# Transformer layer with three gated token mixers, SwiGLU and final norm

A Trainium2 kernel in Tile, and a series of changes to it. Each change is traced through the code, then its result is given.

The kernel runs one stream of matmul groups over units of two weight blocks: `run` fetches weights by DMA into `raw`, `cut` splits them into high and low parts, and `multiply` accumulates three products per block in PSUM banks of tag `acc`. Each group's `after` consumes its accumulators on the scalar and vector engines. Attention, pooling and the transposes of group results are generators that `beside` files under a clock value, and `step_side` advances at most one of them after each unit, so their instructions are interleaved with the matmul stream. Large activations share 14 buffers of tag `slot`, temporaries share `wk`, `t3`, `m` and `st`, and the eight PSUM banks are divided among `acc`, `tp` and `s`. Tracked dependencies between tile accesses in code order, together with the slots of each tag, order the engines.

## The inputs

The reference program's inputs, by name, type and shape:

~~~text
x: float32 [1, 256, 2048]
norm_mix: float32 [1, 2048]
norm_ffn: float32 [1, 2048]
w_in: float32 [1, 2048, 13312]
w_pool: float32 [1, 4, 256, 256]
pool_scale: float32 [1, 1024]
w_br_a: float32 [1, 1024, 2048]
w_br_b: float32 [1, 1024, 2048]
w_br_c: float32 [1, 1024, 2048]
w_out: float32 [1, 2048, 2048]
w_gate: float32 [1, 2048, 5632]
w_up: float32 [1, 2048, 5632]
w_down: float32 [1, 5632, 2048]
rel_bias: float32 [8, 32]
norm_final: float32 [2048]
~~~

## The kernel

This version passes the check below.

~~~python
from contextlib import ExitStack
import numpy as np
import concourse.bass as bass
import concourse.tile as tile
from concourse import mybir
from concourse._compat import with_exitstack
from concourse.masks import make_identity
F32 = mybir.dt.float32
F32R = mybir.dt.float32r
AF = mybir.ActivationFunctionType
OP = mybir.AluOpType
AX = mybir.AxisListType
P = 128
D_MODEL = 2048
SEQ = 256
HEAD_DIM = 128
HEADS = 8
WIDTH = HEADS * HEAD_DIM
POOL_WINDOWS = (2, 4, 8, 16)
POOL_GROUP = 256
D_FF = 5632
REL_BUCKETS = 32
REL_MAX_EXACT = 16
REL_MAX_DIST = 2048
EPS = 1e-6
NEG = -1e30
NT = SEQ // P
KT = D_MODEL // P
CH = 512
PARTS = ((0, 6), (6, 11))
def bucket_spans():
    n = np.arange(SEQ)
    nf = np.maximum(n, 1).astype(np.float32)
    large = REL_MAX_EXACT + (
        np.log(nf / REL_MAX_EXACT) / np.float32(np.log(REL_MAX_DIST / REL_MAX_EXACT))
        * (REL_BUCKETS - REL_MAX_EXACT)
    ).astype(np.int32)
    b = np.where(n < REL_MAX_EXACT, n, np.minimum(large, REL_BUCKETS - 1))
    return [(int(v), int(n[b == v].min()), int(n[b == v].max())) for v in np.unique(b)]
@with_exitstack
def trunk(ctx: ExitStack, tc: tile.TileContext, x, norm_mix, norm_ffn, w_in, w_pool, pool_scale,
          w_br_a, w_br_b, w_br_c, w_out, w_gate, w_up, w_down, rel_bias, norm_final, out):
    nc = tc.nc
    x, out = x[0], out[0]
    w_in, w_pool, w_out = w_in[0], w_pool[0], w_out[0]
    w_br = (w_br_a[0], w_br_b[0], w_br_c[0])
    w_gate, w_up, w_down = w_gate[0], w_up[0], w_down[0]
    const = ctx.enter_context(tc.tile_pool(name="const", bufs=1))
    slots = ctx.enter_context(tc.tile_pool(name="slots", bufs=14))
    wpool = ctx.enter_context(tc.tile_pool(name="wpool", bufs=4))
    work = ctx.enter_context(tc.tile_pool(name="work", bufs=2))
    psum = ctx.enter_context(tc.tile_pool(name="psum", bufs=4, space=bass.MemoryType.PSUM))
    dram = ctx.enter_context(tc.tile_pool(name="dram", bufs=1, space=bass.MemoryType.DRAM))
    ctx.enter_context(tc.manual_schedule())
    uid = [0]
    def name(s):
        uid[0] += 1
        return f"{s}_{uid[0]}"
    def slot(shape, dt=F32):
        return slots.tile([P] + shape, dt, tag="slot", name=name("slot"))
    def wk():
        return work.tile([P, CH], F32, tag="wk", name=name("wk"), bufs=8)
    def t3():
        return work.tile([P, 768], F32, tag="t3", name=name("t3"), bufs=4)
    def bank(tag, bufs):
        return psum.tile([P, CH], F32, tag=tag, name=name(tag), bufs=bufs)
    def tp():
        return bank("tp", 2)
    def f32(ap):
        return ap.bitcast(F32)
    def cols(n):
        return slice(n * CH, (n + 1) * CH)
    def toks(t):
        return slice(t * P, (t + 1) * P)
    def split(hi, lo, src, scale=None):
        if scale is None:
            nc.scalar.activation(hi, src, AF.Copy)
            nc.vector.tensor_tensor(lo, src, f32(hi), OP.subtract)
        else:
            nc.scalar.activation(hi, src, AF.Copy, scale=scale)
            nc.vector.scalar_tensor_tensor(lo, src, scale, f32(hi), OP.mult, OP.subtract)
    def branch():
        return slot([HEADS, SEQ], F32R), slot([HEADS, SEQ], F32R)
    class Halves:
        def __init__(self, n=KT):
            self.hi = [slot([8, SEQ], F32R) for _ in range(n // 8)]
            self.lo = [slot([8, SEQ], F32R) for _ in range(n // 8)]
        def __call__(self, kt):
            return self.hi[kt // 8][:, kt % 8, :], self.lo[kt // 8][:, kt % 8, :]
    xt = [slot([D_MODEL]) for _ in range(NT)]
    def load_x(c):
        for t in range(NT):
            nc.sync.dma_start(xt[t][:, cols(c)], x[toks(t), cols(c)])
    load_x(0)
    nrows = const.tile([40, P], F32, name="nrows")
    nc.scalar.dma_start(nrows[0:16], norm_mix[0].rearrange("(k p) -> k p", p=P))
    nc.scalar.dma_start(nrows[16:32], norm_ffn[0].rearrange("(k p) -> k p", p=P))
    nc.scalar.dma_start(nrows[32:40], pool_scale[0].rearrange("(k p) -> k p", p=P))
    rel = const.tile([HEADS, REL_BUCKETS], F32, name="rel")
    nc.scalar.dma_start(rel, rel_bias)
    ident = const.tile([P, P], F32, name="ident")
    make_identity(nc, ident)
    ncols = const.tile([P, 40], F32, name="ncols")
    pt = tp()
    nc.tensor.transpose(pt[:, :40], nrows, ident[:40, :40])
    nc.vector.tensor_copy(ncols, pt[:, :40])
    def rstd_of(a):
        nc.vector.tensor_reduce(a[:, 4:5], a[:, 0:4], AX.X, OP.add)
        nc.vector.tensor_scalar(a[:, 5:6], a[:, 4:5], 1.0 / D_MODEL, EPS, OP.mult, OP.add)
        nc.scalar.activation(a[:, 6:7], a[:, 5:6], AF.Sqrt)
        r = a[:, 7:8]
        nc.vector.reciprocal(r, a[:, 6:7])
        nc.vector.scalar_tensor_tensor(a[:, 8:9], r, r, a[:, 5:6], OP.mult, OP.mult)
        nc.vector.tensor_scalar(a[:, 8:9], a[:, 8:9], -0.5, 1.5, OP.mult, OP.add)
        nc.vector.tensor_mul(a[:, 9:10], r, a[:, 8:9])
    def stat(tag):
        return [const.tile([P, 10], F32, name=name(tag)) for _ in range(NT)]
    def square_sum(dst, src):
        nc.scalar.activation(wk(), src, AF.Square, accum_out=dst)
    def transposed(dst, srcs, scale=None):
        pt = tp()
        for t in range(NT):
            nc.tensor.transpose(pt[:, toks(t)], srcs[t], ident)
        split(*dst, pt[:, :SEQ], scale)
    st1, st2, st3 = stat("st1"), stat("st2"), stat("st3")
    rstd1 = [st1[t][:, 9:10] for t in range(NT)]
    rstd2 = [st2[t][:, 9:10] for t in range(NT)]
    rstd3 = [st3[t][:, 9:10] for t in range(NT)]
    qscale = [const.tile([P, 1], F32, name=name("qs")) for _ in range(NT)]
    xT = Halves()
    def prepare_x(kt):
        transposed(xT(kt), [xt[t][:, kt * P:(kt + 1) * P] for t in range(NT)], ncols[:, kt:kt + 1])
    side = []
    clock = [0]
    def beside(gen, after=1, lag=2):
        side.append([clock[0] + after, lag, gen])
    def step_side():
        for e in side:
            if e[0] <= clock[0]:
                side.remove(e)
                try:
                    next(e[2])
                    e[0] = clock[0] + e[1]
                    side.append(e)
                except StopIteration:
                    pass
                return True
        return False
    def finish_side():
        while side:
            clock[0] += 1
            step_side()
    class Group:
        def __init__(self, lhs, kts, w, row0, col0, after, before=None, whole=None, staggered=False):
            self.lhs, self.kts, self.w, self.row0, self.col0 = lhs, list(kts), w, row0, col0
            self.after, self.before, self.staggered = after, before, staggered
            self.raw, self.cut = {}, {}
    def fetch(g, i, parts=1):
        if i % 4:
            return
        m = 4
        raw = wpool.tile([P, m, CH], F32, tag="raw", name=name("raw"), bufs=3)
        r = g.row0 + i * P
        for p in range(parts):
            k = m // parts
            src = g.w[r + p * k * P:r + (p + 1) * k * P, g.col0:g.col0 + CH]
            nc.sync.dma_start(raw[:, p * k:(p + 1) * k, :], src.rearrange("(j p) c -> p j c", p=P))
        g.raw[i], g.raw[i + 2] = raw[:, 0:2, :], raw[:, 2:4, :]
    def cut(g, i):
        whi = wpool.tile([P, 2, CH], F32R, tag="whi", name=name("whi"))
        wlo = wpool.tile([P, 2, CH], F32R, tag="wlo", name=name("wlo"))
        split(whi, wlo, g.raw.pop(i))
        g.cut[i] = whi, wlo
    def multiply(g, i, ts=range(NT)):
        whi, wlo = g.cut[i]
        n = len(g.kts)
        if i == 0 and 0 in ts:
            g.acc = [bank("acc", 4) for _ in range(NT)]
        lhs = g.lhs()
        for j in range(2):
            hi, lo = lhs(g.kts[i + j])
            for t in ts:
                nc.tensor.matmul(g.acc[t], hi[:, toks(t)], whi[:, j, :], start=i + j == 0, stop=False)
                nc.tensor.matmul(g.acc[t], lo[:, toks(t)], whi[:, j, :], start=False, stop=False)
        for j in range(2):
            hi, lo = lhs(g.kts[i + j])
            for t in ts:
                nc.tensor.matmul(g.acc[t], hi[:, toks(t)], wlo[:, j, :], start=False, stop=i + j == n - 1)
    def run(groups, startup):
        units = [(g, i) for g in groups for i in range(0, len(g.kts), 2)]
        done = {"fetch": 0, "cut": 0}
        def advance(what, upto):
            while done[what] < min(upto, len(units)):
                u = done[what]
                if what == "fetch":
                    if u in (2, 4, 6):
                        load_x(u // 2)
                    fetch(*units[u], parts=2 if u < 2 else 1)
                else:
                    if u < KT // 2:
                        prepare_x(2 * u)
                        prepare_x(2 * u + 1)
                    cut(*units[u])
                done[what] += 1
        j = 0
        while j < len(units):
            lead = 2 if j < KT // 2 - 2 else 4
            advance("fetch", j + lead + (4 if j else 2))
            advance("cut", j + lead)
            g, i = units[j]
            if i == 0 and g.before:
                g.before()
            if g.staggered and len(g.kts) - i == 8:
                for t in range(NT):
                    for k in range(4):
                        multiply(g, i + 2 * k, [t])
                    g.after(g.acc, t)
                return
            multiply(g, i)
            if j in startup:
                startup[j]()
            if i + 2 == len(g.kts):
                g.after(g.acc)
            clock[0] += 1
            step_side()
            j += 1
    def proj_in(col, after, before=None):
        return Group(lambda: xT, range(KT), w_in, 0, col, after, before)
    live = {}
    def heads_T(key, base, c, scales):
        def before():
            if c == 0:
                live[key] = slot([HEADS, SEQ])
        def turn(ys):
            for t in range(NT):
                pt = tp()
                for j in range(4):
                    nc.tensor.transpose(pt[:, j * P:(j + 1) * P], ys[t][:, j * P:(j + 1) * P], ident)
                nc.vector.tensor_copy(live[key][:, 4 * c:4 * c + 4, toks(t)], pt.rearrange("p (h s) -> p h s", h=4))
                if t == 0:
                    yield
        def after(acc):
            ys = [wk() for _ in range(NT)]
            for t in range(NT):
                nc.scalar.activation(ys[t], acc[t], AF.Copy, scale=scales[t])
            beside(turn(ys), lag=1)
        return proj_in(base + c * CH, after, before)
    def tokens(key, base, c, then=None):
        def before():
            if c == 0:
                live[key] = slot([NT, WIDTH])
        def after(acc):
            for t in range(NT):
                nc.scalar.activation(live[key][:, t, cols(c)], acc[t], AF.Copy, scale=rstd1[t])
            if then:
                then()
        return proj_in(base + c * CH, after, before)
    def qkv(s, base, then):
        return ([heads_T("q" + s, base, c, qscale) for c in range(2)]
                + [heads_T("k" + s, base + WIDTH, c, rstd1) for c in range(2)]
                + [tokens("v" + s, base + 2 * WIDTH, c, then if c else None) for c in range(2)])
    def weighted_values(y, hp, v, pA, pB):
        py = tp().rearrange("p (h s) -> p h s", h=2)
        for i in range(2):
            h = 2 * hp + i
            s = slice(h * HEAD_DIM, (h + 1) * HEAD_DIM)
            nc.tensor.matmul(py[:, i, :], v[:, 0, s], pA[i], start=True, stop=False)
            nc.tensor.matmul(py[:, i, P:], v[:, 1, s], pB[i], start=False, stop=True)
        split(y[0][:, 2 * hp:2 * hp + 2, :], y[1][:, 2 * hp:2 * hp + 2, :], py)
    def bias_rows():
        ext = const.tile([HEADS, 384], F32, name="ext")
        nc.gpsimd.memset(ext, NEG)
        for b, lo, hi in bucket_spans():
            nc.gpsimd.tensor_copy(ext[:, SEQ - 1 - hi:SEQ - lo],
                                  rel[:, b:b + 1].to_broadcast([HEADS, hi - lo + 1]))
        ext_d = dram.tile([HEADS, 384], F32, name="ext_d")
        nc.gpsimd.dma_start(ext_d, ext)
        flipped = slot([HEADS, SEQ])
        nc.gpsimd.dma_start(flipped, bass.AP(tensor=ext_d.tensor, offset=ext_d.offset,
                                             ap=[[1, P], [384, HEADS], [1, SEQ]]))
        swap = const.tile([P, P], F32, name="swap")
        nc.gpsimd.memset(swap, 0.0)
        nc.gpsimd.affine_select(out=swap, in_=swap, pattern=[[1, P]], base=-(P - 1), channel_multiplier=1,
                                compare_op=OP.not_equal, fill=1.0)
        return flipped, swap
    def make_bias(flipped, swap):
        live["bias"] = bias = slot([HEADS, SEQ])
        for hp in range(HEADS // 2):
            pt = tp()
            nc.tensor.matmul(pt, swap, flipped[:, 2 * hp:2 * hp + 2, :].rearrange("p h c -> p (h c)"),
                             start=True, stop=True)
            nc.vector.tensor_copy(bias[:, 2 * hp:2 * hp + 2, :], pt.rearrange("p (h c) -> p h c", h=2))
            yield
    def block_attention(hp):
        qT, kT, v, bias, y = (live[k] for k in ("qa", "ka", "va", "bias", "ya"))
        s1 = bank("s", 2).rearrange("p (h c) -> p h c", h=2)
        s0 = bank("s", 2)[:, :SEQ].rearrange("p (h c) -> p h c", h=2)
        for i in range(2):
            h = 2 * hp + i
            nc.tensor.matmul(s1[:, i, :], qT[:, h, P:], kT[:, h, :], start=True, stop=True)
            nc.tensor.matmul(s0[:, i, :], qT[:, h, :P], kT[:, h, :P], start=True, stop=True)
        hs = slice(2 * hp, 2 * hp + 2)
        pr = t3().rearrange("p (h c) -> p h c", h=2)
        nc.vector.tensor_tensor(pr[:, :, :SEQ], s1, bias[:, hs, :], OP.add)
        nc.vector.tensor_tensor(pr[:, :, SEQ:], s0, bias[:, hs, P:], OP.add)
        st = work.tile([P, 3, 4], F32, tag="st", name=name("st"), bufs=4)
        nc.vector.tensor_reduce(st[:, 0, 0:2], pr[:, :, :SEQ], AX.X, OP.max, negate=True)
        nc.vector.tensor_reduce(st[:, 0, 2:4], pr[:, :, SEQ:], AX.X, OP.max, negate=True)
        parts = [(j + i, pr[:, i, sl]) for j, sl in ((0, slice(0, SEQ)), (2, slice(SEQ, 384))) for i in range(2)]
        for j, p in parts:
            nc.scalar.activation(p, p, AF.Exp, bias=st[:, 0, j:j + 1], accum_out=st[:, 1, j:j + 1])
        yield
        nc.vector.reciprocal(st[:, 2, :], st[:, 1, :])
        for j, p in parts:
            nc.vector.tensor_scalar(p, p, st[:, 2, j:j + 1], None, OP.mult)
        yield
        pA, pB = [], []
        for i in range(2):
            pt = bank("s", 2)
            nc.tensor.transpose(pt[:, 0:P], pr[:, i, SEQ:384], ident)
            nc.tensor.transpose(pt[:, P:2 * P], pr[:, i, 0:P], ident)
            nc.tensor.transpose(pt[:, 2 * P:384], pr[:, i, P:2 * P], ident)
            nc.vector.tensor_copy(pr[:, i, :], pt[:, :384])
            pA.append(pr[:, i, :SEQ])
            pB.append(pr[:, i, SEQ:])
        yield
        weighted_values(y, hp, v, pA, pB)
    tri = const.tile([P, P], F32, name="tri")
    full = const.tile([P, P], F32, name="full")
    def stick_constants():
        nc.gpsimd.memset(tri, -1.0)
        nc.gpsimd.affine_select(out=tri, in_=tri, pattern=[[-1, P]], base=0, channel_multiplier=1,
                                compare_op=OP.is_ge, fill=0.0)
        nc.gpsimd.memset(full, -1.0)
    def strictly_before(ap):
        nc.gpsimd.affine_select(out=ap, in_=ap, pattern=[[0, 2], [1, P]], base=0, channel_multiplier=-1,
                                compare_op=OP.is_gt, fill=0.0)
    def stick_attention(hp):
        qT, kT, v, y = (live[k] for k in ("qc", "kc", "vc", "yc"))
        zA = bank("s", 2)
        zB = bank("s", 2)[:, :SEQ]
        zAh = zA.rearrange("p (h t) -> p h t", h=2)
        zBh = zB.rearrange("p (h t) -> p h t", h=2)
        for i in range(2):
            h = 2 * hp + i
            nc.tensor.matmul(zAh[:, i, :], kT[:, h, :P], qT[:, h, :], start=i == 0, stop=False,
                             skip_group_check=True)
            nc.tensor.matmul(zBh[:, i, :], kT[:, h, P:], qT[:, h, P:], start=i == 0, stop=False,
                             skip_group_check=True)
        e = t3()
        eA = e[:, :CH].rearrange("p (h t) -> p h t", h=2)
        eB = e[:, CH:].rearrange("p (h t) -> p h t", h=2)
        nc.scalar.activation(e[:, :CH], zA, AF.Abs)
        nc.scalar.activation(e[:, CH:], zB, AF.Abs)
        nc.scalar.activation(e, e, AF.Exp, scale=-1.0)
        nc.scalar.activation(e, e, AF.Ln, bias=1.0)
        yield
        nc.vector.scalar_tensor_tensor(e[:, :CH], zA, 0.0, e[:, :CH], OP.max, OP.add)
        nc.vector.scalar_tensor_tensor(e[:, CH:], zB, 0.0, e[:, CH:], OP.max, OP.add)
        strictly_before(eA[:, :, :P])
        strictly_before(eB)
        yield
        for i in range(2):
            nc.tensor.matmul(zAh[:, i, :], tri, eA[:, i, :], start=False, stop=False, skip_group_check=True)
            nc.tensor.matmul(zAh[:, i, P:], full, eB[:, i, :], start=False, stop=i == 1, skip_group_check=True)
            nc.tensor.matmul(zBh[:, i, :], tri, eB[:, i, :], start=False, stop=i == 1, skip_group_check=True)
        nc.scalar.activation(e[:, :CH], zA, AF.Exp)
        nc.scalar.activation(e[:, CH:], zB, AF.Exp)
        strictly_before(eA[:, :, :P])
        strictly_before(eB)
        yield
        weighted_values(y, hp, v, [eA[:, i, :] for i in range(2)], [eB[:, i, :] for i in range(2)])
    def all_stick():
        for hp in range(HEADS // 2):
            yield from stick_attention(hp)
    def window_matrices():
        first, then, bands, at = [], [], slot([D_MODEL]), 0
        for w in POOL_WINDOWS:
            for many, n in ((first, P + 16), (then, P)):
                b = bands[:, at:at + n]
                at += n
                nc.gpsimd.memset(b, 1.0 / w)
                if many is first:
                    for s in range(w - 1):
                        nc.gpsimd.memset(b[:, s:s + 1], 1.0 / (s + 1))
                nc.gpsimd.affine_select(out=b, in_=b, pattern=[[1, n]], base=0, channel_multiplier=-1,
                                        compare_op=OP.is_ge, fill=0.0)
                nc.gpsimd.affine_select(out=b, in_=b, pattern=[[-1, n]], base=w - 1, channel_multiplier=1,
                                        compare_op=OP.is_ge, fill=0.0)
                nc.gpsimd.tensor_tensor(b[:, :P], b[:, :P], ident, OP.subtract)
                many.append(b)
        live["first"], live["then"] = first, then
    def pooling():
        live["yb"] = y = branch()
        u, first, then = live["u"], live["first"], live["then"]
        pT = slot([HEADS, SEQ])
        wp = slot([8, POOL_GROUP])
        nc.sync.dma_start(wp, w_pool.rearrange("g (k p) d -> p (g k) d", p=P))
        for c2 in range(4):
            ps = tp().rearrange("p (h s) -> p h s", h=2)
            for i in range(2):
                c = 2 * c2 + i
                s = slice(c * P, (c + 1) * P)
                nc.tensor.matmul(ps[:, i, :P + 16], u[:, 0, s], first[c2], start=True, stop=False,
                                 skip_group_check=True)
                nc.tensor.matmul(ps[:, i, P:], u[:, 1, s], then[c2], start=False, stop=True,
                                 skip_group_check=True)
            nc.vector.tensor_copy(pT[:, 2 * c2:2 * c2 + 2, :], ps)
            yield
        for g in range(4):
            ps = tp().rearrange("p (h s) -> p h s", h=2)
            for i in range(2):
                for k in range(2):
                    nc.tensor.matmul(ps[:, i, :], wp[:, 2 * g + k, i * P:(i + 1) * P], pT[:, 2 * g + k, :],
                                     start=k == 0, stop=k == 1)
            for i in range(2):
                c = 2 * g + i
                split(y[0][:, c, :], y[1][:, c, :], ps[:, i, :], ncols[:, 32 + c:33 + c])
            yield
    def start_block():
        live["ya"] = branch()
        for hp in range(HEADS // 2):
            beside(block_attention(hp), after=1 + hp, lag=3)
    def start_pooling():
        beside(pooling(), lag=1)
    def start_stick():
        live["yc"] = branch()
        beside(all_stick(), lag=1)
    mT, h, hT = [], [], []
    gates, m = {}, {}
    def gate(n, b):
        def after(acc):
            gates[b] = g = [wk() for _ in range(NT)]
            for t in range(NT):
                nc.scalar.activation(g[t], acc[t], AF.Sigmoid, scale=rstd1[t])
        return proj_in(7 * WIDTH + b * D_MODEL + n * CH, after)
    def br(n, b):
        key = ("ya", "yb", "yc")[b]
        def lhs():
            y = live[key]
            return lambda kt: (y[0][:, kt, :], y[1][:, kt, :])
        def before():
            if n == 0:
                finish_side()
                if b == 0:
                    mT.append(Halves())
        def turn(m):
            for j in range(4):
                transposed(mT[0](4 * n + j), [m[t][:, j * P:(j + 1) * P] for t in range(NT)])
                if j % 2:
                    yield
        def after(acc):
            for t in range(NT):
                g = gates[b][t]
                if b == 0:
                    m[t] = work.tile([P, CH], F32, tag="m", name=name("m"), bufs=2)
                    nc.vector.tensor_mul(m[t], acc[t], g)
                else:
                    nc.vector.tensor_mul(g, acc[t], g)
                    nc.vector.tensor_add(m[t], m[t], g)
            if b == 2:
                beside(turn(dict(m)), lag=1)
        return Group(lhs, range(HEADS), w_br[b], 0, n * CH, after, before)
    def output(n):
        xr = []
        def before():
            if n == 0:
                h.extend(slot([D_MODEL]) for _ in range(NT))
                hT.append(Halves())
            for t in range(NT):
                xr.append(wk())
                nc.sync.dma_start(xr[t], x[toks(t), cols(n)])
        def turn():
            for j in range(4):
                kt = 4 * n + j
                transposed(hT[0](kt), [h[t][:, kt * P:(kt + 1) * P] for t in range(NT)], ncols[:, 16 + kt:17 + kt])
                if j % 2:
                    yield
        def after(acc):
            for t in range(NT):
                nc.vector.tensor_add(h[t][:, cols(n)], acc[t], xr[t])
                square_sum(st2[t][:, n:n + 1], h[t][:, cols(n)])
            beside(turn(), lag=1)
            if n == 3:
                for t in range(NT):
                    rstd_of(st2[t])
        return Group(lambda: mT[0], range(KT), w_out, 0, n * CH, after, before)
    act, sg = {}, {}
    gf = []
    def load_gf():
        gf.append(slot([D_MODEL]))
        nc.sync.dma_start(gf[0], bass.AP(tensor=norm_final.tensor, offset=norm_final.offset,
                                         ap=[[0, P], [1, D_MODEL]]))
    def ff_gate(f):
        def after(acc):
            for t in range(NT):
                sg[t] = wk()
                nc.scalar.activation(sg[t], acc[t], AF.Silu, scale=rstd2[t])
        return Group(lambda: hT[0], range(KT), w_gate, 0, f * CH, after)
    def ff_up(f):
        def turn(a):
            for j in range(4):
                transposed((act[f][:, j, :], act[f][:, 4 + j, :]), [a[t][:, j * P:(j + 1) * P] for t in range(NT)])
                if j % 2:
                    yield
        def after(acc):
            act[f] = slot([8, SEQ], F32R)
            for t in range(NT):
                nc.vector.scalar_tensor_tensor(sg[t], acc[t], rstd2[t], sg[t], OP.mult, OP.mult)
            beside(turn(dict(sg)), lag=1)
        return Group(lambda: hT[0], range(KT), w_up, 0, f * CH, after)
    def down(part, n):
        f0, f1 = PARTS[part]
        last = part == len(PARTS) - 1
        cs = cols(n)
        def lhs():
            return lambda kt: (act[kt // 4][:, kt % 4, :], act[kt // 4][:, 4 + kt % 4, :])
        def before():
            if part == 0 and n == 0:
                load_gf()
        def after(acc, *t):
            for t in t or range(NT):
                nc.vector.tensor_add(h[t][:, cs], acc[t], h[t][:, cs])
                if last:
                    square_sum(st3[t][:, n:n + 1], h[t][:, cs])
                    if n < 3:
                        nc.vector.tensor_mul(h[t][:, cs], h[t][:, cs], gf[0][:, cs])
                    else:
                        final_norm(t)
        return Group(lhs, range(4 * f0, 4 * f1), w_down, f0 * CH, n * CH, after, before, staggered=last and n == 3)
    def final_norm(t):
        rstd_of(st3[t])
        r = rstd3[t]
        for n in (3, 1, 2, 0):
            hn = h[t][:, cols(n)]
            if n == 3:
                nc.vector.scalar_tensor_tensor(hn, hn, r, gf[0][:, cols(n)], OP.mult, OP.mult)
            elif n == 0:
                nc.vector.tensor_scalar(hn, hn, r, None, OP.mult)
            else:
                nc.scalar.activation(hn, hn, AF.Copy, scale=r)
            nc.sync.dma_start(out[toks(t), cols(n)], hn)
    groups = qkv("a", 0, start_block)
    groups += [tokens("u", 3 * WIDTH, c, start_pooling if c else None) for c in range(2)]
    groups += qkv("c", 4 * WIDTH, start_stick)
    for n in range(D_MODEL // CH):
        groups += [gate(n, b) for b in range(3)] + [br(n, b) for b in range(3)]
    groups += [output(n) for n in range(D_MODEL // CH)]
    for part, (f0, f1) in enumerate(PARTS):
        for f in range(f0, f1):
            groups += [ff_gate(f), ff_up(f)]
        groups += [down(part, n) for n in range(D_MODEL // CH)]
    def first_norm():
        for t in range(NT):
            rstd_of(st1[t])
            nc.vector.tensor_scalar(qscale[t], rstd1[t], HEAD_DIM ** -0.5, None, OP.mult)
    def squares(c):
        for t in range(NT):
            square_sum(st1[t][:, c:c + 1], xt[t][:, cols(c)])
        if c == 3:
            first_norm()
    startup = {c + 3: (lambda c=c: squares(c)) for c in range(4)}
    flipped, swap = bias_rows()
    stick_constants()
    beside(make_bias(flipped, swap), after=10, lag=2)
    beside((window_matrices() for _ in range(1)), after=14)
    run(groups, startup)
_INS = ["x", "norm_mix", "norm_ffn", "w_in", "w_pool", "pool_scale", "w_br_a", "w_br_b", "w_br_c",
        "w_out", "w_gate", "w_up", "w_down", "rel_bias", "norm_final"]
_OUTS = [((1, SEQ, D_MODEL), "float32")]
def kernel(**inputs):
    import concourse.bacc as bacc
    from concourse.bass_utils import run_bass_kernel_spmd
    nc = bacc.Bacc("TRN2", target_bir_lowering=False, num_devices=1)
    arrays, args = {}, []
    for n in _INS:
        a = np.ascontiguousarray(inputs[n])
        arrays[f"in_{n}_dram"] = a
        args.append(nc.dram_tensor(f"in_{n}_dram", a.shape, mybir.dt.from_np(a.dtype), kind="ExternalInput").ap())
    for i, (shape, dtype) in enumerate(_OUTS):
        dt = mybir.dt.from_np(np.dtype(dtype))
        args.append(nc.dram_tensor(f"out_{i}_dram", shape, dt, kind="ExternalOutput").ap())
    with tile.TileContext(nc) as tc:
        trunk(tc, *args)
    r = run_bass_kernel_spmd(nc, [arrays], core_ids=[0])
    return r.results[0]["out_0_dram"]
~~~

## The check

Each version is built for the chip and then run in the instruction-level simulator with its race detector on. The run must end, and the outputs must be finite and agree with the reference within bounds. A version can fail by a data race (a PSUM bank conflict among them), a semaphore race, a deadlock, NaN or inf, wrong values, a read of memory that it has not written, or a refusal by the build. The simulator fills memory that was never written with NaN and refuses most reads of bytes that still belong to an earlier tile. Tile gives a tile its slot at its first write; tiles of one tag take their slots in the order in which the code first writes them, while other ready work may be reordered; a deadlock over slots is found when the kernel is built.

## Change 1, to the kernel above

~~~diff
--- before.py
+++ after.py
@@ -132,7 +132,7 @@
         transposed(xT(kt), [xt[t][:, kt * P:(kt + 1) * P] for t in range(NT)], ncols[:, kt:kt + 1])
     side = []
     clock = [0]
-    def beside(gen, after=1, lag=2):
+    def beside(gen, after=2, lag=2):
         side.append([clock[0] + after, lag, gen])
     def step_side():
         for e in side:
@@ -420,7 +420,7 @@
     def start_block():
         live["ya"] = branch()
         for hp in range(HEADS // 2):
-            beside(block_attention(hp), after=1 + hp, lag=3)
+            beside(block_attention(hp), after=2 + hp, lag=3)
     def start_pooling():
         beside(pooling(), lag=1)
     def start_stick():
~~~

The change raises the default `after` of `beside` from 1 to 2 and starts each `block_attention` generator one unit later. Two things are to be checked: whether each `turn` writes its blocks of `mT`, `hT` and `act` before `multiply` reads them, and whether tiles of tags `s` and `t3` are released in an order that lets the shifted `block_attention` steps obtain theirs.

`run` adds one to the clock and calls `step_side` after every unit up to the staggered tail. With `after=2` and `lag=1`, a `turn` filed in a group's last unit, when no other entry is due, does its halves after the first and second units of the next group. The `turn` of `br(3, 2)` writes `mT` blocks 12 to 15, which `output(0)` multiplies in its seventh and eighth units. The `turn` of `output(3)` writes `hT` blocks 12 to 15, which `ff_gate(0)` reads in its seventh and eighth. `act[5]` is read in units 11 and 12 of `down(0, 0)`, and `act[10]` in units 9 and 10 of `down(1, 0)`. Every write precedes its read in the code.

`start_block` runs at clock 47, so the four generators are due at 49 to 52. With `lag=3`, their first steps fall at 49–52, second at 53–56, third at 57–60 and fourth at 61–64. The two `s` banks of a first or third step are last read inside that same step, so none crosses a `yield`. Each `pr` lives from first step to fourth: four tiles against `bufs=4`. `stick_attention`, the other user of both tags, starts at 113. Each first write finds a slot.

Verdict: it passes the check.

Result: the version passed the check.

## Change 2, to the kernel above

~~~diff
--- before.py
+++ after.py
@@ -59,7 +59,7 @@
     def slot(shape, dt=F32):
         return slots.tile([P] + shape, dt, tag="slot", name=name("slot"))
     def wk():
-        return work.tile([P, CH], F32, tag="wk", name=name("wk"), bufs=8)
+        return work.tile([P, CH], F32, tag="wk", name=name("wk"), bufs=7)
     def t3():
         return work.tile([P, 768], F32, tag="t3", name=name("t3"), bufs=4)
     def bank(tag, bufs):
@@ -320,9 +320,10 @@
             nc.tensor.transpose(pt[:, 0:P], pr[:, i, SEQ:384], ident)
             nc.tensor.transpose(pt[:, P:2 * P], pr[:, i, 0:P], ident)
             nc.tensor.transpose(pt[:, 2 * P:384], pr[:, i, P:2 * P], ident)
-            nc.vector.tensor_copy(pr[:, i, :], pt[:, :384])
-            pA.append(pr[:, i, :SEQ])
-            pB.append(pr[:, i, SEQ:])
+            prT = work.tile([P, 384], F32, tag="prT", name=name("prT"), bufs=2)
+            nc.vector.tensor_copy(prT, pt[:, :384])
+            pA.append(prT[:, :SEQ])
+            pB.append(prT[:, SEQ:])
         yield
         weighted_values(y, hp, v, pA, pB)
     tri = const.tile([P, P], F32, name="tri")
@@ -425,7 +426,8 @@
         beside(pooling(), lag=1)
     def start_stick():
         live["yc"] = branch()
-        beside(all_stick(), lag=1)
+        for hp in range(HEADS // 2):
+            beside(stick_attention(hp), after=1 + 4 * hp, lag=2)
     mT, h, hT = [], [], []
     gates, m = {}, {}
     def gate(n, b):
~~~

The change cuts the `wk` buffers to seven, copies transposed probabilities into a new two-buffer `prT` tag, and registers four `stick_attention` generators separately. Two things are to be checked: whether two `prT` slots suffice for the tiles live across interleaved `block_attention` steps, and whether each `stick_attention` finishes with `zA` and `zB` before the next one first writes the two `s` banks.

`start_block` files the four `block_attention` generators for 48 to 51 with `lag=3`, so third steps fall at clocks 56 to 59 and fourth steps at 60 to 63. Each third step writes two `prT` tiles, and their only readers are the matmuls of `weighted_values` in the fourth. At 56 the first generator fills both `prT` slots until 60. At 57 the second one's transposes fill both `s` banks, and its first `tensor_copy(prT, ...)` waits for a `prT` slot, so the banks stay held. At 58 the third one's first transpose waits for an `s` bank.

The kernel's `tc.manual_schedule()` makes each engine issue its instructions in the order in which the code writes them. The first generator's `weighted_values` stands behind that transpose, so `prT` is never released. Later `multiply` calls stand behind it too, which starves `whi` and `raw`.

`start_stick` files its generators for 112, 116, 120 and 124 with `lag=2`. At 116 `step_side` meets the second entry ahead of the refiled first, whose `zA` and `zB` still hold both banks until its third step. This second fault lies some 58 units later than the first. The build ends in a deadlock.

Verdict: it deadlocks.

Result: the version deadlocked.

~~~text
DeadlockException: Deadlock detected!
Tile prT_258_1518 (needed by I-1519, InstTensorCopy from kernel.py::324) is waiting for a slot of tag 'prT' of pool 'work' (bufs=2); all of that tag's slots are held by prT_250_1488, prT_252_1494.
Tile s_264_1544 (needed by I-1545, InstMatmult from kernel.py::320) is waiting for a slot of tag 's' of pool 'psum' (bufs=2); all of that tag's slots are held by s_257_1514, s_259_1520.
Tile whi_275_1586 (needed by I-1588, InstActivation from kernel.py::77) is waiting for a slot of tag 'whi' of pool 'wpool' (bufs=4); all of that tag's slots are held by whi_247_1466, whi_253_1496, whi_262_1528, whi_268_1556.
Tile raw_274_1584 (needed by I-1585, InstDMACopy from kernel.py::167) is waiting for a slot of tag 'raw' of pool 'wpool' (bufs=3); all of that tag's slots are held by raw_241_1420, raw_246_1464, raw_261_1526.
[cut]
~~~

## Change 3, to the kernel above

~~~diff
--- before.py
+++ after.py
@@ -59,7 +59,7 @@
     def slot(shape, dt=F32):
         return slots.tile([P] + shape, dt, tag="slot", name=name("slot"))
     def wk():
-        return work.tile([P, CH], F32, tag="wk", name=name("wk"), bufs=8)
+        return work.tile([P, CH], F32, tag="wk", name=name("wk"), bufs=7)
     def t3():
         return work.tile([P, 768], F32, tag="t3", name=name("t3"), bufs=4)
     def bank(tag, bufs):
~~~

The change reduces the buffers of the `wk` tag from eight to seven. Two things are to be checked: whether the six gate tiles held in `gates` leave enough `wk` slots for every other tile live until `br` consumes them, and whether the `wk` tiles `xr`, `sg` and those of `square_sum` are each released before a later first write needs their slot.

Each `gate` takes two `wk` tiles, so `gate(n, 0)` to `gate(n, 2)` hold six. They are read in the `after` of `br(n, 0)`, `br(n, 1)` and `br(n, 2)`, and `gate(n + 1, 0)` writes its first tile only after the last of these. Between the first gate's `after` and that of `br(n, 2)` no other code writes a `wk` tile: the last `heads_T` `turn` ended in the second `kc` group's wake, and `output(0)` requests `xr` after `br(3, 2)`. Six of seven slots are in use.

The `ys` of `heads_T` are two tiles, read by a `turn` that ends within five units of being filed, before the next group's `after`. A tile of `square_sum` has no reader, so it is free once its activation is done. `output(n)` holds two `xr` tiles from `before` to the `tensor_add` in `after`, plus the tiles of `square_sum`: four at most. `sg` is two tiles, written in `ff_gate` and last read by the `turn` of `ff_up`, whose second half comes one unit after filing. The next `ff_gate` writes its pair eight units after that filing. In code order no first write ever meets seven held slots.

Verdict: it passes the check.

Result: the version passed the check.

## Change 4, to the kernel above

~~~diff
--- before.py
+++ after.py
@@ -320,9 +320,10 @@
             nc.tensor.transpose(pt[:, 0:P], pr[:, i, SEQ:384], ident)
             nc.tensor.transpose(pt[:, P:2 * P], pr[:, i, 0:P], ident)
             nc.tensor.transpose(pt[:, 2 * P:384], pr[:, i, P:2 * P], ident)
-            nc.vector.tensor_copy(pr[:, i, :], pt[:, :384])
-            pA.append(pr[:, i, :SEQ])
-            pB.append(pr[:, i, SEQ:])
+            prT = work.tile([P, 384], F32, tag="prT", name=name("prT"), bufs=4)
+            nc.vector.tensor_copy(prT, pt[:, :384])
+            pA.append(prT[:, :SEQ])
+            pB.append(prT[:, SEQ:])
         yield
         weighted_values(y, hp, v, pA, pB)
     tri = const.tile([P, P], F32, name="tri")
@@ -370,9 +371,6 @@
         strictly_before(eB)
         yield
         weighted_values(y, hp, v, [eA[:, i, :] for i in range(2)], [eB[:, i, :] for i in range(2)])
-    def all_stick():
-        for hp in range(HEADS // 2):
-            yield from stick_attention(hp)
     def window_matrices():
         first, then, bands, at = [], [], slot([D_MODEL]), 0
         for w in POOL_WINDOWS:
@@ -425,7 +423,8 @@
         beside(pooling(), lag=1)
     def start_stick():
         live["yc"] = branch()
-        beside(all_stick(), lag=1)
+        for hp in range(HEADS // 2):
+            beside(stick_attention(hp), after=1 + 4 * hp, lag=2)
     mT, h, hT = [], [], []
     gates, m = {}, {}
     def gate(n, b):
~~~

The change copies transposed probabilities into a four-buffer `prT` tag, removes `all_stick`, and registers four `stick_attention` generators at staggered clocks. Two things are to be checked: whether each `stick_attention` finishes with `zA` and `zB` before the next one first writes the two `s` banks, and whether four `prT` slots, within SBUF, suffice for the tiles live across interleaved `block_attention` steps.

`start_stick` runs at clock 111 and files its generators for 112, 116, 120 and 124 with `lag=2`. The first writes `zA` and `zB`, both `s` banks, at 112, steps again at 114 and is refiled at the end of `side` for 116. At 116 the scan meets the second generator first. Its first matmul needs an `s` bank while the first generator's `tri` and `full` matmuls, the next accesses of both banks, stand behind it on the tensor engine. This place does not hold.

Third steps of `block_attention` fall at 56 to 59 and fourth steps at 60 to 63, so eight `prT` tiles are wanted before any is released, against four slots. Space fails as well. Per partition, `slots` takes 14 × 8 = 112 KiB, `wpool` 24 + 16 + 16 = 56, and `const` between 4 and 5. The Trainium skill's page "SBUF — State Buffer" gives about 208 KiB usable, which leaves about 35. `work` needs 16 for `wk`, 12 for `t3`, 4 for `m`, a little for `st` and 4 × 1.5 = 6 for `prT`: over 38.

The pools close inside `trunk`, while slot waits are worked out on leaving `tile.TileContext`. The build refuses `work` first.

Verdict: the build refuses it.

Result: the version was refused by the build.

~~~text
ValueError: Not enough space for pool "work" with 38.25 kb per partition, max_allocated=0 in MemoryType.SB. There was 35.125 kb per partition left
  Pool allocated at kernel.py:51
  line 583, in kernel: trunk(tc, *args)
~~~

## Change 5, on top of change 1

~~~diff
--- before.py
+++ after.py
@@ -132,7 +132,7 @@
         transposed(xT(kt), [xt[t][:, kt * P:(kt + 1) * P] for t in range(NT)], ncols[:, kt:kt + 1])
     side = []
     clock = [0]
-    def beside(gen, after=2, lag=2):
+    def beside(gen, after=1, lag=2):
         side.append([clock[0] + after, lag, gen])
     def step_side():
         for e in side:
~~~

The change returns the default `after` of `beside` to 1 and leaves the `block_attention` start at `2 + hp`. Two things are to be checked: whether each `turn`, stepped in the unit that registers it, reads only tiles already written, and whether the `block_attention` steps obtain and release tiles of tags `s`, `t3` and `st` in an order that always leaves a slot for the next first write.

With `after=1` a generator is due at the clock value that `run` reaches right after the registering unit. Each caller writes the sources before its `beside` line: `ys` by the Copy activations in `heads_T`, `m` by the multiplies and adds in `br`, `h` by `tensor_add` in `output`, and `sg` by `scalar_tensor_tensor` in `ff_up`. The transposes in a `turn` therefore follow those writes in the code, and the dependencies on the tiles order the engines. `u` and `vc` are likewise written before `then()` files pooling or `all_stick`.

`start_block` runs at clock 47 and files the four generators for 49 to 52. With `lag=3`, first steps fall at 49–52, second at 53–56, third at 57–60, fourth at 61–64. Pooling, due at 64, stands behind the last of them and starts at 65. An `s` bank is written and last read inside one step, so two suffice. `st` lives from first to second step and `pr` from first to fourth: four tiles each against `bufs=4`. The stick generators touch `s` and `t3` from 112 on, when all are released.

Verdict: it passes the check.

Result: the version passed the check.

## Change 6, to the kernel above

~~~diff
--- before.py
+++ after.py
@@ -320,9 +320,10 @@
             nc.tensor.transpose(pt[:, 0:P], pr[:, i, SEQ:384], ident)
             nc.tensor.transpose(pt[:, P:2 * P], pr[:, i, 0:P], ident)
             nc.tensor.transpose(pt[:, 2 * P:384], pr[:, i, P:2 * P], ident)
-            nc.vector.tensor_copy(pr[:, i, :], pt[:, :384])
-            pA.append(pr[:, i, :SEQ])
-            pB.append(pr[:, i, SEQ:])
+            prT = work.tile([P, 384], F32, tag="prT", name=name("prT"), bufs=4)
+            nc.vector.tensor_copy(prT, pt[:, :384])
+            pA.append(prT[:, :SEQ])
+            pB.append(prT[:, SEQ:])
         yield
         weighted_values(y, hp, v, pA, pB)
     tri = const.tile([P, P], F32, name="tri")
@@ -425,7 +426,8 @@
         beside(pooling(), lag=1)
     def start_stick():
         live["yc"] = branch()
-        beside(all_stick(), lag=1)
+        for hp in range(HEADS // 2):
+            beside(stick_attention(hp), after=1 + 4 * hp, lag=2)
     mT, h, hT = [], [], []
     gates, m = {}, {}
     def gate(n, b):
~~~

The change copies transposed probabilities into a four-buffer `prT` tag and makes `start_stick` register four `stick_attention` generators, leaving `all_stick` defined. Two things are to be checked: whether four `prT` slots, within SBUF, cover the tiles live between the third and fourth `block_attention` steps, and whether the `s` banks behind `zA` and `zB` are free when the next `stick_attention` first writes them.

`start_block` files its generators for 48 to 51 with `lag=3`, so third steps fall at clocks 56 to 59 and fourth steps at 60 to 63. Each third step writes two `prT` tiles that `weighted_values` reads in the fourth, so eight are live at 60 against four slots. Space fails too. `wk` takes 8 × 2 = 16 KiB of a partition, `t3` 4 × 3 = 12, `m` 4, `st` a quarter, and `prT` 4 × 1.5 = 6, so `work` needs over 38. About 208 KiB is usable; `slots` takes 112, `wpool` 56 and `const` between 4 and 5, which leaves about 35.

`start_stick` files four generators for 112, 116, 120 and 124 with `lag=2`. The first holds both `s` banks as `zA` and `zB` until its third step. That step is due at 116, but the refiled entry stands at the end of `side`, so the second generator's first matmul comes ahead of it. Both banks are still held there, so this place fails as well.

Pool sizes are settled as the pools close inside `trunk`; slot waits are worked out later, on leaving `tile.TileContext`. The build refuses `work` before either slot circle is examined.

Verdict: the build refuses it.

Result: the version was refused by the build.

~~~text
ValueError: Not enough space for pool "work" with 38.25 kb per partition, max_allocated=0 in MemoryType.SB. There was 35.125 kb per partition left
  Pool allocated at kernel.py:51
  line 586, in kernel: trunk(tc, *args)
~~~

## Change 7, on top of change 1

~~~diff
--- before.py
+++ after.py
@@ -420,7 +420,7 @@
     def start_block():
         live["ya"] = branch()
         for hp in range(HEADS // 2):
-            beside(block_attention(hp), after=2 + hp, lag=3)
+            beside(block_attention(hp), after=1 + hp, lag=3)
     def start_pooling():
         beside(pooling(), lag=1)
     def start_stick():
~~~

The change starts each `block_attention` generator one unit earlier, at `1 + hp`, and keeps the default `after` of `beside` at 2. Two things are to be checked: whether `qa`, `ka`, `va` and `bias` are completely written before the `block_attention` steps that read them, and whether the generators' interleaving leaves a free `s` bank and `t3` tile at each first write.

`qa` and `ka` are written by the `turn` generators of `heads_T`, filed at units 7, 15, 23 and 31 with the default 2. Sharing units with `make_bias` and `window_matrices`, the `turn` pairs of `qa` end at clocks 11 and 20, and those of `ka` at 26 and 34. `make_bias` starts at 10, and its fourth step, at 17, writes the last two heads of `bias`. `va` is written by the activations of `tokens` at units 39 and 47, and the second `after` calls `start_block` only behind them. The first `block_attention` step comes at 48, so all four inputs are complete in code order.

The generators are due at 48 to 51 with `lag=3`: first steps at 48–51, second at 52–55, third at 56–59, fourth at 60–63. A first step reads its two `s` banks with its own additions, and a third step copies each of its banks out itself, so no bank crosses a `yield` and two suffice. `pr` lives from first to fourth step, which makes four tiles for four `t3` buffers. The stick generator, filed at 111, starts at 113, long after the last release.

Verdict: it passes the check.

Result: the version passed the check.
